# A change to a kernel

A Trainium2 kernel in raw Bass. Each change is traced through the code before it is run; then its result is given, and at the end why.

## The inputs

From the reference program:

~~~python
D_MODEL = 2048
BATCH = 1
SEQ = 256
DEPTH = 1
DEC_BATCH = 8
DEC_SEQ = 4
PAST_LEN = 2048
PAGE_SIZE = 128
HG_HEADS = 16
HG_DK = 128
HG_DV = 128
HG_CHUNK = 32
GDN_QK_HEADS = 16
GDN_V_HEADS = 32
GDN_DK = 128
GDN_DV = 128
GDN_CHUNK = 64
CONV_W = 4
D_FF = 4 * D_MODEL
NORM_EPS = 1e-6
HG_W = HG_HEADS * HG_DK
HG_VW = HG_HEADS * HG_DV
GDN_QK_W = GDN_QK_HEADS * GDN_DK
GDN_V_W = GDN_V_HEADS * GDN_DV
CONV_CH = 2 * GDN_QK_W + GDN_V_W
GDN_SCALE = GDN_DK ** -0.5
IN_SPLITS = (HG_W, HG_W, HG_VW, HG_VW, GDN_QK_W, GDN_QK_W, GDN_V_W, GDN_V_W, GDN_V_HEADS, GDN_V_HEADS, D_MODEL, D_MODEL)
N_IN = 4 * HG_W + 2 * GDN_QK_W + 2 * GDN_V_W + 2 * GDN_V_HEADS + 2 * D_MODEL
kernel_name = "hybrid_hgrn2_gdn_decoder_step"
_drawn_inputs = setup_inputs
def setup_inputs(seed: int = 0) -> dict:
    key = jax.random.key(seed)
    ks = jax.random.split(key, 24)
    f32 = jnp.float32
    def nrm(k, shape, scale):
        return jax.random.normal(k, shape, f32) * scale
    dt = jnp.exp(jax.random.uniform(ks[14], (DEPTH, GDN_V_HEADS), f32, math.log(1e-3), math.log(1e-1)))
    return {
        "x_prompt": nrm(ks[0], (BATCH, SEQ, D_MODEL), 1.0),
        "x_sample": nrm(ks[1], (DEC_BATCH, DEC_SEQ, D_MODEL), 1.0),
        "state_hgrn": nrm(ks[2], (DEPTH, DEC_BATCH, HG_HEADS, HG_DK, HG_DV), 0.5),
        "state_gdn": nrm(ks[3], (DEPTH, DEC_BATCH, GDN_V_HEADS, GDN_DK, GDN_DV), 0.1),
        "cache_conv": nrm(ks[4], (DEPTH, DEC_BATCH, CONV_W - 1, CONV_CH), 1.0),
        "c_prompt": nrm(ks[5], (BATCH, D_MODEL), 1.0),
        "c_sample": nrm(ks[6], (DEC_BATCH, D_MODEL), 1.0),
        "lb_logits": nrm(ks[7], (DEPTH + 1, HG_W), 0.1),
        "w_ada": nrm(ks[8], (DEPTH, D_MODEL, 6 * D_MODEL), 0.5 * D_MODEL ** -0.5),
        "b_ada": nrm(ks[9], (DEPTH, 6 * D_MODEL), 0.02),
        "norm_g": 1.0 + nrm(ks[10], (DEPTH, 4, D_MODEL), 0.02),
        "w_in": nrm(ks[11], (DEPTH, D_MODEL, N_IN), D_MODEL ** -0.5),
        "conv_w": nrm(ks[12], (DEPTH, CONV_W, CONV_CH), CONV_W ** -0.5),
        "A_log": jnp.log(jax.random.uniform(ks[13], (DEPTH, GDN_V_HEADS), f32, 1.0, 16.0)),
        "dt_bias": dt + jnp.log(-jnp.expm1(-dt)),
        "hg_norm_g": 1.0 + nrm(ks[15], (DEPTH, HG_DV), 0.02),
        "gdn_norm_g": 1.0 + nrm(ks[16], (DEPTH, GDN_DV), 0.02),
        "w_out_hg": nrm(ks[17], (DEPTH, HG_VW, D_MODEL), HG_VW ** -0.5),
        "w_out_gdn": nrm(ks[18], (DEPTH, GDN_V_W, D_MODEL), GDN_V_W ** -0.5),
        "w_o": nrm(ks[19], (DEPTH, D_MODEL, D_MODEL), D_MODEL ** -0.5),
        "w_up": nrm(ks[20], (DEPTH, D_MODEL, D_FF), D_MODEL ** -0.5),
        "w_down": nrm(ks[21], (DEPTH, D_FF, D_MODEL), D_FF ** -0.5),
    }
def setup_inputs(seed=0):
    import zlib
    import numpy as np
    out = dict(_drawn_inputs(seed))
    spreads = {}
    factors = {}
    for name, (base, spread) in spreads.items():
        noise = np.random.default_rng([zlib.crc32(name.encode()), seed]).standard_normal(out[name].shape)
        drawn = base * np.exp(spread * noise) if base else spread * noise
        out[name] = jnp.asarray(drawn.astype(out[name].dtype))
    for name, factor in factors.items():
        out[name] = (out[name] * factor).astype(out[name].dtype)
    return out
~~~

## The kernel

This version passes the check below. Parts that the changes do not touch are left out, as marked.

~~~python
from contextlib import ExitStack
import concourse.bass as bass
from concourse import mybir
F32 = mybir.dt.float32
F32R = mybir.dt.float32r
ALU = mybir.AluOpType
ACT = mybir.ActivationFunctionType
TABLE_SET = "natural_log_exp_and_others"
P = 128
RAW = 8
SPLIT = 4
PK = 4
AHEAD = 3
EPS = 1e-6
SIGNALS = (
# ... lines 16 to 18 left out
    "chunk_exp tab_made "
    "hi_made lo_made piece_used acc_free0 acc_free1 "
    "h_qexp h_qden h_qrec h_sc h_fden h_frec h_f h_k h_ln h_scan h_diff h_e h_decayed h_decayed_p "
# ... lines 22 to 28 stand in the diff
    "t_den t_out t_stored0 t_stored1 t_in0 t_in1 t_s2 t_s3 m_hi m_lo w_sum w_ss w_ln w_rs w_h w_hsq "
    "w_xin0 w_xin1 w_clear w_t2 w_xturned b_lo b_hi y_turned y_out y_stored"
).split()
# ... lines 32 to 38 stand in the diff
    "f_sq": "b_lo",
}
EARLIER = 16
def atleast0(count):
    return max(count, 0) if isinstance(count, int) else count
class At:
    def __init__(self, slab, n=0, slabs=0):
        self.slab0, self.n, self.slabs = slab, n, slabs
        self.piece0, self.pieces = 4 * slab, 4 * slabs
    def pieces_before(self, k):
        return self.piece0 + k + self.n * self.pieces
    def slot(self, k, ring):
        return (self.piece0 + k) % ring
    def loads_done(self, k):
        return 16 * ((self.piece0 + k) // RAW + 1) + self.n * (16 * self.pieces // RAW)
    def bank(self, slab):
        return (self.slab0 + slab) % 2
    def drained(self, slab):
        return (self.slab0 + slab) // 2 + self.n * (self.slabs // 2)
def hybrid_layer(nc, x_prompt, x_sample, state_hgrn, state_gdn, cache_conv, c_prompt, c_sample, lb_logits,
# ... lines 59 to 64 left out
    T = TP + NS
    KT = D // P
    HH = state_hgrn.shape[2]
    GH = state_gdn.shape[2]
    GJ = GH // 2
# ... lines 70 to 94 left out
    S_GA0 = S_H1 + 4 * (HH - 1)
    S_GA1 = S_GA0 + 4
# ... lines 97 to 99 left out
    HALF = GJ // 2
    S_WB1 = S_G1 + 6 * HALF
    S_G2 = S_WB1 + KT
    S_GB0 = S_G2 + 6 * (GJ - 1 - HALF)
    S_GB1 = S_GB0 + 6
# ... lines 105 to 112 left out
    with ExitStack() as ctx:
        def scoped(stack):
            def sb(name, shape, dt=F32):
                return stack.enter_context(nc.sbuf_tensor(name, shape, dt))
            return sb
        sb = scoped(ctx)
        sg = {n: ctx.enter_context(nc.semaphore(n)) for n in SIGNALS}
# ... lines 120 to 132 left out
        ones = sb("ones", [P, P])
# ... lines 134 to 141 left out
        pa = sb("pa", [P, 2, T])
        pb = sb("pb", [P, 2, T])
        tab = sb("tab", [P, GH, 27])
        with ExitStack() as front:
# ... lines 146 to 150 left out
            with ExitStack() as part:
# ... lines 152 to 165 left out
                bgT = sb("bgT", [P, 3, 2 * GH])
                gx = sb("gx", [P, 2, 2, GH])
                gxs = sb("gxs", [NS, NB, GH])
# ... lines 169 to 176 stand in the diff
                hX = sb("h_X", [P, 4, T])
                htok = sb("h_tok", [P, 4, P])
                htoks = sb("h_toks", [P, 2, P])
# ... lines 180 to 185 left out
                hsc = sb("h_sc", [P, 2])
        UW = 3 + TP + NB * (3 + TS)
        CW = UW - 3
        with ExitStack() as part:
# ... lines 190 to 192 left out
            gce = sb("g_ce", [P, UW])
# ... lines 194 to 202 left out
            gqp = sb("g_qp", [P, 3, 2, P])
# ... lines 204 to 236 left out
            gcw = sb("g_cw", [P, 4, 4])
# ... lines 238 to 254 left out
        acc = [ctx.enter_context(nc.psum_tensor(f"acc{i}", [P, 512], F32)) for i in range(2)]
# ... lines 256 to 259 left out
        def loop(eng, body, slab, slabs, count, apart=0):
            for n in range(apart):
                body(At(slab, n, slabs), n)
            with eng.Fori(apart, count) as n:
                body(At(slab, n, slabs), n)
# ... lines 265 to 272 left out
        def _(sp):
# ... lines 274 to 312 left out
            def pair(weights, row, off):
                def body(at, n):
                    for k in range(2):
                        slab(at, k, weights, row, off + k * P + n * (2 * P))
# ... lines 317 to 359 left out
            sp.wait_ge(sg["g_tail_stored"], 96 * GJ)
        M_WA, M_WB1, M_GB, M_WB2 = KT, 2 * KT, 3 * KT, 4 * KT
        @block.tensor
        def _(pe):
# ... lines 364 to 405 left out
            def products(at, k, hi, lo, between=None):
                bank = acc[at.bank(k)]
                pe.wait_ge(sg[f"acc_free{at.bank(k)}"], at.drained(k))
# ... lines 409 to 436 left out
            def hgrn_steps(s, n):
# ... lines 438 to 476 left out
                if s == 19:
                    pe.wait_ge(sg["h_sq"], n + 1)
                    mm(R[4][:, 0:T], ones[:, :], hsq[:, :], start=True, stop=True).then_inc(sg["h_ss"], 1)
# ... lines 480 to 487 left out
            def plain(hi, lo):
                def body(at, n):
                    for k in range(2):
                        products(at, k, hi, lo)
# ... lines 492 to 496 left out
            def delta_first(s, j):
# ... lines 498 to 503 left out
                if s == 42:
# ... lines 505 to 513 left out
                    last.then_inc(sg["g_turned"], 1)
# ... lines 515 to 517 left out
                if s == 45:
                    pe.wait_ge(sg["g_tokqk"], EARLIER + j + 1)
                    pe.wait_ge(sg["g_qp"], j + 1)
# ... lines 521 to 528 left out
                    last.then_inc(sg["g_qk_turned"], 1)
# ... lines 530 to 538 left out
            def delta_second(s, n, halos):
# ... lines 540 to 660 left out
                if s == 44:
# ... lines 662 to 664 left out
                    mm(R[4][:, 0:T], ones[:, :], gn1[:, 1, :], start=True, stop=True).then_inc(sg["g_oss"], 1)
# ... lines 666 to 672 left out
            def delta_body(first):
                def body(at, n):
                    def between(s):
                        delta_first(s, n + first + 1) if s < 40 else None
                        delta_second(s, n + first, n + first + 2)
                        delta_first(s, n + first + 1) if s >= 40 else None
                    for k in range(6):
                        products(at, k, ahi, alo, between)
# ... lines 681 to 694 left out
            def sum_channels(v):
                pe.wait_ge(sg["w_sum"], v * KT)
                mm(R[2][:, 0:T], ones[:, :], tsum[:, :], start=True, stop=True).then_inc(sg["w_ss"], 1)
# ... lines 698 to 731 left out
        def _(act):
# ... lines 733 to 736 left out
            f(ce[:, 0, 16:16 + P], R[3][:, P:2 * P], ACT.Exp, scale=-1.0).then_inc(sg["c_exp"], 1)
            act.wait_ge(sg["lb_diff"], 1)
            f(lbx[:, 2:4, :], lbx[:, 0:2, :], ACT.Exp).then_inc(sg["lb_exp"], 1)
# ... lines 740 to 746 left out
            f(xss[:, 1, :], xss[:, 0, :], ACT.Ln, scale=1.0 / D, bias=eps[:, :]).then_inc(sg["pro_act"], 1)
            act.wait_ge(sg["pro_act"], 4)
            f(xss[:, 2, :], xss[:, 1, :], ACT.Exp, scale=-0.5).then_inc(sg["x_rs"], 1)
            def ada(n):
                for k in range(2):
# ... lines 752 to 754 left out
                    f(modrow[:, k, :], acc[k][0:NC, :], ACT.Copy).then_inc(sg["ada_rows"], 1)
# ... lines 756 to 774 left out
            f(bg[0:GH, 1, :], acc[0][0:GH, 0:T], ACT.Exp, scale=-1.0).then_inc(sg["beta_exp"], 1)
# ... lines 776 to 778 left out
            f(bg[GH:2 * GH, 3, :], bg[GH:2 * GH, 2, :], ACT.Exp, scale=-1.0)
            f(bgc[GH:2 * GH, 2:3], bgc[GH:2 * GH, 1:2], ACT.Exp).then_inc(sg["soft_exp"], 1)
            act.wait_ge(sg["soft_den"], 1)
            f(bg[GH:2 * GH, 2, :], bg[GH:2 * GH, 4, :], ACT.Ln).then_inc(sg["soft_ln"], 1)
            act.wait_ge(sg["chunk_sums"], 1)
# ... lines 784 to 799 stand in the diff
                if s == 22:
                    act.wait_ge(sg["h_diff"], i + 1)
# ... lines 802 to 804 left out
                    f(hE[:, 0, :], hD[:, 0, :], ACT.Exp)
                    f(hE[:, 1, :], hD[:, 0, :], ACT.Exp, scale=-1.0)
                    f(hE[:, 2, :], hG[:, :], ACT.Exp)
                    f(hE[:, 3, :], hD[:, 1, :], ACT.Exp).then_inc(sg["h_e"], 1)
                if s == 24:
                    slab_done(at, 2)
                    act.wait_ge(sg["h_turned"], i)
# ... lines 812 to 819 stand in the diff
                    act.wait_ge(sg["h_o"], n)
                    f(htok[:, :, :], R[2][:, :].rearrange("p (a d) -> p a d", d=P), ACT.Copy)
# ... lines 822 to 826 left out
                if s == 20:
                    act.wait_ge(sg["h_ss"], n + 1)
                    act.wait_ge(sg["h_t1"], n)
                    f(hse[:, :], R[4][:, 0:T], ACT.Ln, scale=1.0 / P, bias=eps[:, :]).then_inc(sg["h_ssln"], 1)
                    act.wait_ge(sg["h_ssln"], n + 1)
                    f(hrs[:, :], hse[:, :], ACT.Exp, scale=-0.5).then_inc(sg["h_rs"], 1)
# ... lines 833 to 835 left out
            def hgrn(at, i, n):
                for s in range(33):
                    if s % 2 == 0 and s < 32:
                        split_hi(at, s // 2)
                    if n is not None:
                        hgrn_prev(s, n)
# ... lines 842 to 865 stand in the diff
            loop(act, only_hi, S_WA, 2, KT // 2)
            def delta_own(at, s, j):
                if s in (8, 16, 24, 32):
# ... lines 869 to 871 left out
                    src = acc[at.bank(k)]
                    f(gU[:, k, 3:3 + TP], src[:, 0:TP], ACT.Copy)
                    f(sample_of(gU[:, k, :], TS)[:, :, 3:], src[:, TP:T].rearrange("p (b t) -> p b t", t=TS),
                      ACT.Copy).then_inc(sg[f"acc_free{at.bank(k)}"], 1)
                if s in (12, 20, 28, 36):
                    k = (s - 12) // 8
                    act.wait_ge(sg["g_tap"], 4 * j + k + 1)
# ... lines 879 to 884 stand in the diff
                        m = P if a < 2 else NS
                        for k in range(2):
# ... lines 887 to 889 left out
                    f(gss[:, 1], gss[:, 0], ACT.Ln, bias=eps[:, :]).then_inc(sg["g_ssln"], 1)
                    act.wait_ge(sg["g_ssln"], EARLIER + j + 1)
                    f(gss[:, 2], gss[:, 1], ACT.Exp, scale=-0.5).then_inc(sg["g_rs"], 1)
                    act.wait_ge(sg["g_tail_turned"], j + 1)
                    act.wait_ge(sg["g_tail_stored"], 96 * j)
                    f(gto[:, :, :], R[6][0:27, :].rearrange("p (k d) -> p k d", d=P), ACT.Copy).then_inc(sg["g_tail_out"], 1)
                if s == 45:
# ... lines 897 to 899 left out
                    for a in range(3):
                        m = P if a < 2 else NS
                        for e in range(2):
                            last = f(gqp[0:m, a, e, :], gtq[0:m, a, :], ACT.Copy, scale=gsc[0:m, e, 3 + a:4 + a])
                    last.then_inc(sg["g_qp"], 1)
                if s == 46:
                    act.wait_ge(sg["g_qk_turned"], j + 1)
# ... lines 907 to 913 left out
                if s in (47, 48):
                    k = s - 47
                    slab_done(at, 4 + k)
# ... lines 917 to 922 stand in the diff
                    for a in range(2):
                        f(gGR[:, a].rearrange("p k e s -> p (k e s)"), R[2 + a][:, :], ACT.Exp)
                    f(gGRs[:, :].rearrange("p k e s -> p (k e s)"), R[5][0:NS, 0:128], ACT.Exp).then_inc(sg["g_ex"], 1)
# ... lines 926 to 932 left out
                if s == 12:
                    act.wait_ge(sg["g_uts"], EARLIER + n + 1)
                    f(gQW[:, :, :, 1, :], R[7][:, 0:2 * NS].rearrange("p (e b t) -> p e b t", e=2, t=TS), ACT.Copy,
                      scale=-1.0).then_inc(sg["g_qw"], 1)
# ... lines 937 to 943 left out
                if s == 28:
                    act.wait_ge(sg["g_w"], n + 1)
                    f(gPU[:, :, :], R[3][:, :].rearrange("p (q s) -> p q s", s=P), ACT.Copy, scale=-1.0).then_inc(sg["g_wcp"], 1)
# ... lines 947 to 960 left out
                if s == 44:
                    act.wait_ge(sg["g_oss"], n + 1)
                    act.wait_ge(sg["g_olo"], n)
                    for e in range(2):
                        f(gn2[:, e, :], (R[7], R[4])[e][:, 0:T], ACT.Ln, scale=1.0 / P, bias=eps[:, :]).then_inc(sg["g_ossln"], 1)
                    act.wait_ge(sg["g_ossln"], 2 * n + 2)
                    f(gn1[:, :, :], gn2[:, :, :], ACT.Exp, scale=-0.5).then_inc(sg["g_ors"], 1)
# ... lines 968 to 980 left out
            loop(act, lambda at, n: delta(at, n + 1, n, n), S_G1, 6, HALF, apart=1)
            def first_half(at, n):
                for k in range(2):
                    slab_hi(at, k)
                    slab_done(at, k)
                    act.wait_ge(sg[f"t_stored{k}"], 16 * (M_WB1 // 2 + n))
                    f(pb[:, k, :], acc[at.bank(k)][:, 0:T], ACT.Copy).then_inc(sg[f"acc_free{at.bank(k)}"], 1)
            loop(act, first_half, S_WB1, 2, KT // 2)
            loop(act, lambda at, n: delta(at, n + 1 + HALF, n + HALF, n), S_G2, 6, GJ - 1 - HALF)
            for s in range(49):
                if s % 2 == 0 and s < 48:
# ... lines 992 to 999 stand in the diff
                    act.wait_ge(sg["t_s3"], 2 * n + k + 1)
                    f(mhi[:, bass.ds(2 * n + k, 1), :].squeeze(1), tt[:, k, :], ACT.Copy).then_inc(sg["m_hi"], 1)
            loop(act, both, S_WB2, 2, KT // 2)
            def block_of(t, n, k):
                return t[:, bass.ds(2 * n + k, 1), :].squeeze(1)
            def mixed(at, n):
                for k in range(2):
# ... lines 1007 to 1009 left out
                    f(block_of(mix, n, k), acc[at.bank(k)][:, 0:T], ACT.Copy)
                    f(tt[:, k, :], acc[at.bank(k)][:, 0:T], ACT.Square).then_inc(sg[f"acc_free{at.bank(k)}"], 1)
            loop(act, mixed, S_WO, 2, KT // 2, apart=1)
            def norm(v):
                act.wait_ge(sg["w_ss"], v)
                act.wait_ge(sg["w_t1"], EARLIER + KT * (v - 1))
                f(tsum2[:, :], R[2][:, 0:T], ACT.Ln, scale=1.0 / D, bias=eps[:, :]).then_inc(sg["w_ln"], 1)
                act.wait_ge(sg["w_ln"], v)
                f(trs[:, :], tsum2[:, :], ACT.Exp, scale=-0.5).then_inc(sg["w_rs"], 1)
# ... lines 1019 to 1030 left out
            with act.Fori(0, FG) as g:
                with act.Fori(0, KT // 2) as n:
                    at = At(S_FF, n + g * KT, 2)
                    for k in range(2):
# ... lines 1035 to 1037 left out
                        f(tt[:, k, :], acc[at.bank(k)][:, 0:T], ACT.Relu).then_inc(sg[f"acc_free{at.bank(k)}"], 1)
# ... lines 1039 to 1044 left out
            def result_squares(n):
                for k in range(2):
                    for b in range(2):
                        act.wait_ge(sg[f"acc_free{At(S_END).bank(b)}"], At(S_END).drained(b))
# ... lines 1049 to 1060 left out
        def _(dve):
            ts, tt_, stt, rec = nc.vector.tensor_scalar, nc.vector.tensor_tensor, nc.vector.scalar_tensor_tensor, nc.vector.reciprocal
            copy = nc.vector.tensor_copy
            MUL, ADD, SUB = ALU.mult, ALU.add, ALU.subtract
# ... lines 1065 to 1093 left out
            ts(xs[:, :], xs[:, :], xss[0:NS, 2, 2:3], None, MUL).then_inc(sg["x_scaled"], 1)
            def ada(n):
                for k in range(2):
                    c = 2 * n + k
                    dve.wait_ge(sg["ada_turned"], c + 1)
                    tt_(mod[:, bass.ds(4 * c, 4), :], R[6 + k][:, 0:4 * NC].rearrange("p (q v) -> p q v", v=NC),
                        vec[:, 1, bass.ds(4 * c, 4)].unsqueeze(2).to_broadcast([P, 4, NC]), ADD).then_inc(sg["ada_free"], 1)
# ... lines 1101 to 1107 left out
            def modulate(out, src, scale, shift, inner, last):
# ... lines 1109 to 1111 left out
                tt_(so, ss_, scale(1), MUL).then_inc(sg[inner[0]], 1)
                dve.wait_ge(sg[inner[0]], inner[1])
                tt_(so, so, shift(1), ADD).then_inc(sg[last], 1)
# ... lines 1115 to 1129 left out
            def slab_lo(at, k):
                for q in range(4):
                    split_lo(at, 4 * k + q)
            def drained(at, k):
                dve.wait_ge(sg[f"acc_free{at.bank(k)}"], at.drained(k) + 1)
# ... lines 1135 to 1142 left out
            ts(bg[hi2, 1, :], acc[0][hi2, 0:T], bgc[hi2, 0:1], None, ADD).then_inc(sg["acc_free0"], 1)
            dve.wait_ge(sg["acc_free0"], 1)
            dve.wait_ge(sg["soft_exp"], 2)
            ts(bg[hi2, 4, :], bg[hi2, 3, :], 1.0, None, ADD).then_inc(sg["soft_den"], 1)
            dve.wait_ge(sg["soft_ln"], 1)
            step(ts(bg[hi2, 3, :], bg[hi2, 1, :], 0.0, None, ALU.max))
            step(tt_(bg[hi2, 4, :], bg[hi2, 3, :], bg[hi2, 2, :], ADD))
            ts(bg[hi2, 0, :], bg[hi2, 4, :], bgc[hi2, 2:3], -1.0, MUL, MUL).then_inc(sg["bg_made"], 1)
# ... lines 1151 to 1153 left out
            for a in range(2):
                for c in range(2):
                    ts(gx[:, a, c, :], bgT[:, a, GH:2 * GH], cm64[:, c:c + 1], None, MUL)
            for b in range(NB):
                last = ts(gxs[:, b, :], bgT[0:NS, 2, GH:2 * GH], cm4[:, b:b + 1], None, MUL)
# ... lines 1159 to 1176 left out
                p_, s_ = ap[:, 0:TP].rearrange("p (c t) -> p c t", t=HC), ap[:, TP:T].rearrange("p (b t) -> p b t", t=TS)
                kp, ks = (HC // 2, TS // 2) if which == "middle" else (HC - 1, TS - 1)
                return (p_[:, :, kp:kp + 1].to_broadcast([P, NHC, HC]), s_[:, :, ks:ks + 1].to_broadcast([P, NB, TS]))
# ... lines 1180 to 1191 stand in the diff
                    silu(at, 0, i, "q", hq[:, :])
                    copy(hsc[:, :], lbt[:, i, :] if isinstance(i, int) else lbt[:, bass.ds(i, 1), :].squeeze(1)).then_inc(sg["h_sc"], 1)
# ... lines 1194 to 1205 stand in the diff
                    dve.wait_ge(sg["h_ln"], i + 1)
                    nc.vector.tensor_tensor_scan(hG[:, :], reset[:, :], hlf[:, :], 0.0, MUL, ADD).then_inc(sg["h_scan"], 1)
                    dve.wait_ge(sg["h_scan"], i + 1)
                    g_, mid, end = by_chunk(hG), at_chunk(hG, "middle"), at_chunk(hG, "end")
# ... lines 1210 to 1214 left out
                if s == 23:
# ... lines 1216 to 1218 left out
                    tt_(hX[:, 0, :], hq[:, :], hE[:, 0, :], MUL)
                    tt_(hX[:, 1, :], hk[:, :], hE[:, 1, :], MUL).then_inc(sg["h_decayed"], 1)
                if s == 32:
                    silu(at, 3, i, "g", hsg[:, :])
            def hgrn_prev(at, s, n):
# ... lines 1224 to 1229 left out
                if s == 10:
# ... lines 1231 to 1233 left out
                    for c in range(NHC):
# ... lines 1235 to 1237 left out
                        else:
                            dve.wait_ge(sg["h_step"], 8 * n + c)
                            end = c * HC + HC - 1
                            stt(hS[:, c, :], hS[:, c - 1, :], hE[:, 2, end:end + 1], add, MUL, ADD).then_inc(sg["h_step"], 1)
                    dve.wait_ge(sg["h_s0"], 16 * (n + 1))
                    for b in range(NB):
                        end = TP + b * TS + TS - 1
                        stt(hSn[:, b, :], hS0[:, b, :], hE[:, 2, end:end + 1], R[2 + b // 4][:, (b % 4) * P:(b % 4 + 1) * P],
                            MUL, ADD).then_inc(sg["h_new"], 1)
                if s == 21:
# ... lines 1248 to 1251 left out
                    dve.wait_ge(sg[f"acc_free{at.bank(1)}"], at.drained(1))
                    tt_(hof[:, :], ht1[:, :], hsg[:, :], MUL).then_inc(sg["h_out"], 1)
                if s == 24:
                    dve.wait_ge(sg["h_ohi"], n + 1)
                    o_, h_ = (olo[:, n, :], ohi[:, n, :]) if isinstance(n, int) else \
                        (olo[:, bass.ds(n, 1), :].squeeze(1), ohi[:, bass.ds(n, 1), :].squeeze(1))
                    tt_(o_, hof[:, :], h_.bitcast(F32), SUB).then_inc(sg["h_olo"], 1)
            def hgrn(at, i, n):
                for s in range(33):
                    if s % 2 == 0 and s < 32:
                        split_lo(at, s // 2)
                    if n is not None:
                        hgrn_prev(at, s, n)
# ... lines 1265 to 1289 stand in the diff
                    dve.wait_ge(sg[f"t_in{k}"], 16 * n + 16)
                    dve.wait_ge(sg[f"t_stored{k}"], 16 * (M_WA // 2 + n))
                    dve.wait_ge(sg["piece_used"], at.pieces_before(4 * k + 4))
                    tt_(pb[:, k, :], acc[at.bank(k)][:, 0:T], pa[:, k, :], MUL).then_inc(sg[f"acc_free{at.bank(k)}"], 1)
            loop(dve, gated, S_WA, 2, KT // 2)
            drained(At(S_WA, KT // 2 - 1, 2), 0)
            drained(At(S_WA, KT // 2 - 1, 2), 1)
# ... lines 1297 to 1305 left out
            def delta_own(at, s, j):
                if s == 0:
                    for k, (first, mul, size) in enumerate(((0, 1, 1), (GJ, 1, 1), (2 * GJ, 2, 2))):
                        src = taps[:, :, first + j * mul:first + j * mul + size] if isinstance(j, int) else \
                            taps[:, :, bass.ds(first + j * mul, size)]
                        last = copy(gcw[:, k:k + size, :].rearrange("p b a -> p a b"), src)
                    last.then_inc(sg["g_cw"], 1)
                    dve.wait_ge(sg["g_halo_turned"], j + 1)
                    copy(sample_of(gU[:, :, :], 0)[:, :, :, 0:3], R[7][:, 0:96].rearrange("p (c b s) -> p c b s", c=4, b=NB)
                         ).then_inc(sg["g_halo"], 1)
                if s in (10, 18, 26, 34):
                    k = (s - 10) // 8
                    drained(at, k)
                    dve.wait_ge(sg["g_cw"], EARLIER + j + 1)
                    dve.wait_ge(sg["g_halo"], j + 1)
                    dve.wait_ge(sg["g_cexp"], 4 * j + k)
                    dve.wait_ge(sg["g_c"], 4 * j + k)
                    dve.wait_ge(sg["g_z"], 2 * j)
                    ts(gca[:, 0:CW], gU[:, k, 0:CW], gcw[:, k, 0:1], None, MUL).then_inc(sg["g_part"], 1)
                    for a in range(1, 4):
                        dve.wait_ge(sg["g_part"], EARLIER + 3 * (4 * j + k) + a)
                        stt(gca[:, 0:CW], gU[:, k, a:a + CW], gcw[:, k, a:a + 1], gca[:, 0:CW], MUL,
                            ADD).then_inc(sg["g_part" if a < 3 else "g_tap"], 1)
# ... lines 1329 to 1338 stand in the diff
                    tt_(gC[:, k, TP:T].rearrange("p (b t) -> p b t", t=TS), sample_of(gca[:, :], TS)[:, :, 0:TS],
                        sample_of(gce[:, :], TS)[:, :, 0:TS], MUL).then_inc(sg["g_c"], 1)
# ... lines 1341 to 1350 left out
                if s == 44:
                    dve.wait_ge(sg["g_rs"], EARLIER + j + 1)
                    dve.wait_ge(sg["g_sc"], EARLIER + j + 1)
                    dve.wait_ge(sg["g_qk_turned"], j)
                    for a in range(3):
                        m, bank = (P if a < 2 else NS), (R[2], R[3], R[5])[a]
                        ts(gtq[0:m, a, :], bank[0:m, 0:P], gss[0:m, 2, a, 0:1], QSCALE, MUL, MUL)
                        last = ts(gtk[0:m, a, :], bank[0:m, P:2 * P], gss[0:m, 2, a, 1:2], None, MUL)
                    last.then_inc(sg["g_tokqk"], 1)
                    for a in range(3):
                        m, bank = (P if a < 2 else NS), (R[2], R[3], R[5])[a]
                        for e in range(2):
                            last = ts(gbv[0:m, a, e, :], bank[0:m, (2 + e) * P:(3 + e) * P], gsc[0:m, e, a:a + 1], None, MUL)
                    last.then_inc(sg["g_tokv"], 1)
                if s in (47, 48):
# ... lines 1366 to 1379 stand in the diff
                    dve.wait_ge(sg["g_kk"], EARLIER + n + 1)
                    dve.wait_ge(sg["g_lev"], 6 * n)
# ... lines 1382 to 1408 left out
                if s == 15:
                    dve.wait_ge(sg["g_qws"], n + 1)
                    tt_(guTs[:, :, :].rearrange("p e (b t) -> p e b t", t=TS), R[7][:, 64:128].rearrange("p (e b t) -> p e b t", e=2, t=TS),
                        gqws[:, :, :, 1, :], ADD).then_inc(sg["g_vt"], 1)
                if s in (20, 26):
# ... lines 1414 to 1416 left out
                    for a in range(2):
                        h_ = gS0[:, e, 4 * a:4 * a + 4, :]
                        last = tt_(h_, h_, R[4 + a][:, :].rearrange("p (b v) -> p b v", v=P), ADD)
                    last.then_inc(sg["g_snew"], 1)
                if s in (30, 34, 38, 41):
# ... lines 1422 to 1426 left out
                    for e in range(2):
# ... lines 1428 to 1430 left out
                        else:
                            last = stt(gS[:, c, e, :], gS[:, c - 1, e, :], gsc[:, e, 15 + c:16 + c], add, MUL, ADD)
                    last.then_inc(sg["g_st"], 1)
                if s == 42:
                    dve.wait_ge(sg["g_ocp"], EARLIER + n + 1)
                    for e in range(2):
                        last = tt_(go[:, e, TP:T].rearrange("p (b t) -> p b t", t=TS),
                                   (R[7], R[4])[e][:, TP:T].rearrange("p (b t) -> p b t", t=TS), gqws[:, e, :, 0, :], ADD)
# ... lines 1439 to 1455 left out
                        split_lo(at, s // 2)
            dve.wait_ge(sg["g_zero"], 1)
# ... lines 1458 to 1475 stand in the diff
                for k in range(2):
                    slab_lo(at, k)
# ... lines 1478 to 1480 left out
                    tt_(tu[:, k, :], acc[at.bank(k)][:, 0:T], tin[:, k, 1, :], ADD).then_inc(sg[f"acc_free{at.bank(k)}"], 1)
                    drained(at, k)
                    tt_(tu[:, k, :], tu[:, k, :], tin[:, k, 2, :], MUL).then_inc(sg["t_s2"], 1)
                    dve.wait_ge(sg["t_s2"], m + 1)
                    tt_(tt[:, k, :], tu[:, k, :], tin[:, k, 0, :], ADD).then_inc(sg["t_s3"], 1)
# ... lines 1486 to 1488 left out
            loop(dve, both, S_WB2, 2, KT // 2)
# ... lines 1490 to 1493 left out
            def add_square(total, k):
                dve.wait_ge(sg["w_sum"], total)
                tt_(tsum[:, :], tsum[:, :], tt[:, k, :], ADD).then_inc(sg["w_sum"], 1)
            dve.wait_ge(sg["w_clear"], 1)
            def mixed(at, n):
                for k in range(2):
                    slab_lo(at, k)
                    drained(at, k)
                    add_square(2 * n + k, k)
            loop(dve, mixed, S_WO, 2, KT // 2, apart=1)
# ... lines 1504 to 1506 left out
            def residual(n):
                for k in range(2):
# ... lines 1509 to 1520 left out
                    tt_(rs_, us, xsm, ADD).then_inc(sg["w_h"], 1)
# ... lines 1522 to 1527 left out
            def feed_input(n):
                for k in range(2):
# ... lines 1530 to 1541 left out
                    tt_(us, is_, wide(sh_), ADD).then_inc(sg["b_tmp"], 1)
# ... lines 1543 to 1547 left out
            with dve.Fori(0, FG) as g:
                with dve.Fori(0, KT // 2) as n:
                    at = At(S_FF, n + g * KT, 2)
                    for k in range(2):
                        slab_lo(at, k)
                        drained(at, k)
# ... lines 1554 to 1559 left out
                with dve.Fori(0, KT // 2) as n:
                    at = At(S_FF, n + g * KT + KT // 2, 2)
                    for k in range(2):
                        slab_lo(at, k)
                        dve.wait_ge(sg["piece_used"], at.pieces_before(4 * k + 4))
                        dve.wait_ge(sg[f"acc_free{at.bank(k)}"], at.drained(k))
                        mb = block_of(mix, n, k)
                        tt_(mb, mb, acc[at.bank(k)][:, 0:T], ADD).then_inc(sg[f"acc_free{at.bank(k)}"], 1)
# ... lines 1568 to 1572 left out
            def result_rows(n):
                for k in range(2):
# ... lines 1575 to 1585 left out
                    tt_(us, is_, rs_, ADD).then_inc(sg["w_h"], 1)
            repeat(dve, result_rows, KT // 2)
        @block.gpsimd
        def _(pool):
            pt, ps = nc.gpsimd.tensor_tensor, nc.gpsimd.tensor_scalar
            MUL, SUB = ALU.mult, ALU.subtract
# ... lines 1592 to 1646 left out
            def decayed(i):
# ... lines 1648 to 1651 left out
                pt(hX[:, 3, :], hk[:, :], hE[:, 3, :], MUL).then_inc(sg["h_decayed_p"], 1)
# ... lines 1653 to 1672 left out
            def save(t, j, k):
                pool.dma_start(scratch(t, j), pb[:, k, :]).then_inc(sg[f"t_stored{k}"], 16)
            def saved(blocks):
                for k in range(2):
                    pool.wait_ge(sg[f"t_stored{k}"], 8 * blocks)
            with pool.Fori(0, KT // 2) as n:
                for k in range(2):
                    pool.wait_ge(sg["t_out"], 2 * n + k + 1)
                    save(gate_d, 2 * n + k, k)
            saved(KT)
            def load_gate(j, k):
                pool.dma_start(pa[:, k, :], scratch(gate_d, j)).then_inc(sg[f"t_in{k}"], 16)
            for k in range(2):
                pool.wait_ge(sg[f"acc_free{At(S_WA).bank(k)}"], At(S_WA).drained(k))
                load_gate(k, k)
            with pool.Fori(1, KT // 2) as n:
                at = At(S_WA, n, 2)
                for k in range(2):
                    pool.wait_ge(sg[f"acc_free{at.bank(k)}"], at.drained(k))
                    save(merged_d, 2 * n - 2 + k, k)
                    load_gate(2 * n + k, k)
            for k in range(2):
                at = At(S_WA + KT - 2)
                pool.wait_ge(sg[f"acc_free{at.bank(k)}"], at.drained(k) + 1)
                save(merged_d, KT - 2 + k, k)
            cols = ((0, 1, 1), (GJ, 1, 1), (2 * GJ, 2, 2))
            def conv_cols(t, j, c):
                first, mul, size = cols[c]
# ... lines 1701 to 1708 left out
            def store_tail(j, and_state=False):
# ... lines 1710 to 1712 left out
                for c in range(3):
                    pool.dma_start(conv_cols(conv_prompt[0, 0], j, c), gto[0:3, places[c], :]).then_inc(sg["g_tail_stored"], 16)
                    pool.dma_start(conv_cols(conv_sample[0].rearrange("b s c -> (b s) c"), j, c), gto[3:27, places[c], :]
                                   ).then_inc(sg["g_tail_stored"], 16)
# ... lines 1717 to 1810 left out
            with pool.Fori(0, KT // 2) as n:
                at = At(S_WB1, n, 2)
                for k in range(2):
                    pool.wait_ge(sg[f"acc_free{at.bank(k)}"], at.drained(k) + 1)
# ... lines 1815 to 1818 left out
            def save_gates(first, count):
                for k in range(first, first + count):
                    pool.wait_ge(sg["t_out"], KT + k + 1)
# ... lines 1822 to 1827 left out
            with pool.Fori(3, KT // 2) as n:
                for k in range(2):
                    pool.wait_ge(sg["t_out"], KT + 2 * n + k + 1)
# ... lines 1831 to 1872 left out
~~~

## The check

Each version is built for the chip and then run in the instruction-level simulator with its race detector on. The run must end, and the outputs must be finite and agree with the reference within bounds. A version can fail by a data race, a semaphore race, a deadlock, NaN or inf, wrong values, a read of memory that it has not written, or a refusal by the build. The simulator fills memory that was never written with NaN and refuses most reads of bytes that still belong to an earlier tile.

## Change 1, to the kernel above

~~~diff
--- before.py
+++ after.py
@@ -22,7 +22,7 @@
     "h_gexp h_gden h_grec h_turned h_at h_tok h_spread h_ds h_step h_s0 h_new h_o h_sq h_ss h_ssln h_rs "
     "h_t1 h_out h_ohi h_olo h_stored "
     "g_zero g_cc g_halo_turned g_halo g_tap g_cexp g_c g_tail g_tail_turned g_tail_out "
-    "g_tail_stored g_turned g_qp g_qk_turned "
+    "g_tail_stored g_turned g_qp g_cw g_part g_qk_turned "
     "g_attn g_lev g_t1 g_pu g_pucp g_ut g_unew g_tnew g_w g_vn g_ds g_st g_ws "
     "g_qw g_sw g_qws g_vtt g_vns g_vx g_dss g_s0 g_sdec g_snew g_o g_osq g_oss g_ossln "
     "g_ors g_ohi g_olo g_zexp g_z g_stored g_stored_s "
@@ -32,7 +32,7 @@
 COUNTS_ON = {
     "g_d": "h_turned", "g_kk": "h_ds", "g_l1": "h_ss", "g_uts": "h_o", "g_ss": "h_qexp", "g_ssln": "h_ln",
     "g_rs": "h_gexp", "g_qkt": "h_tok", "g_qpt": "h_sq", "g_ex": "h_ssln", "g_wcp": "h_rs", "g_ocp": "h_e",
-    "g_cw": "h_qden", "g_part": "h_qrec", "g_cden": "h_gden", "g_crec": "h_grec", "g_zden": "h_fden",
+    "g_cden": "h_gden", "g_crec": "h_grec", "g_zden": "h_fden",
     "g_zrec": "h_frec", "g_sc": "h_sc", "g_tokv": "h_f", "g_tokqk": "h_k", "g_a": "h_scan", "g_qkm": "h_diff",
     "g_u1": "h_decayed", "g_oadd": "h_at", "g_ot1": "h_t1", "g_out": "h_out", "g_gr": "h_spread",
     "g_tokd": "h_decayed_p", "g_vt": "h_olo", "f_hi": "m_hi", "f_lo": "m_lo", "w_t1": "t_s3", "b_tmp": "t_s2",
@@ -169,8 +169,8 @@
                 bgs = sb("bgs", [P, 576])
             with ExitStack() as part:
                 sb = scoped(part)
-                hq, hf, hk, hlf, hG, hi_, he, hden, hsg, hse = (sb(f"h_{n}", [P, T]) for n in
-                                                                ("q", "f", "k", "lf", "G", "i", "e", "den", "sg", "se"))
+                hq, hf, hk, hlf, hG, hi_, he, hsg, hse = (sb(f"h_{n}", [P, T]) for n in
+                                                                ("q", "f", "k", "lf", "G", "i", "e", "sg", "se"))
                 hsq, hrs, ht1, hof = (sb(f"h_{n}", [P, T]) for n in ("sq", "rs", "t1", "of"))
                 hD = sb("h_D", [P, 2, T])
                 hE = sb("h_E", [P, 4, T])
@@ -784,16 +784,24 @@
             f(bgs[:, 0:128], R[5][:, 0:128], ACT.Exp)
             f(bgs[0:NS, 128:192], R[5][0:NS, 128:192], ACT.Exp)
             f(bgs[:, 192:576], R[3][:, 0:384], ACT.Exp).then_inc(sg["chunk_exp"], 1)
+            def sigmoid(buf, out, exp_done, log_done, result):
+                act.wait_ge(*exp_done)
+                f(buf, buf, ACT.Ln, bias=ones[:, 0:1]).then_inc(log_done[0], 1)
+                act.wait_ge(*log_done)
+                f(out, buf, ACT.Exp, scale=-1.0).then_inc(result, 1)
             def hgrn_own(at, s, i):
                 if s == 8:
                     slab_done(at, 0)
-                    act.wait_ge(sg["h_gden"], i)
+                    act.wait_ge(sg[f"acc_free{at.bank(1)}"], at.drained(1))
                     f(he[:, :], acc[at.bank(0)][:, 0:T], ACT.Exp, scale=-1.0).then_inc(sg["h_qexp"], 1)
+                    sigmoid(he[:, :], he[:, :], (sg["h_qexp"], i + 1), (sg["h_qden"], i + 1), sg["h_qrec"])
                 if s == 16:
                     slab_done(at, 1)
-                    act.wait_ge(sg["h_qden"], i + 1)
+                    act.wait_ge(sg[f"acc_free{at.bank(0)}"], at.drained(0) + 1)
                     f(he[:, :], acc[at.bank(1)][:, 0:T], ACT.Exp,
                       scale=-1.0).then_inc(sg[f"acc_free{at.bank(1)}"], 1)
+                    sigmoid(he[:, :], he[:, :], (sg[f"acc_free{at.bank(1)}"], at.drained(1) + 1), (sg["h_fden"], i + 1),
+                            sg["h_frec"])
                 if s == 19:
                     act.wait_ge(sg["h_f"], i + 1)
                     f(hlf[:, :], hf[:, :], ACT.Ln).then_inc(sg["h_ln"], 1)
@@ -812,8 +820,9 @@
                     f(hi_[:, :], acc[at.bank(2)][:, 0:T], ACT.Copy).then_inc(sg[f"acc_free{at.bank(2)}"], 1)
                 if s == 32:
                     slab_done(at, 3)
-                    act.wait_ge(sg["h_fden"], i + 1)
+                    act.wait_ge(sg["h_f"], i + 1)
                     f(he[:, :], acc[at.bank(3)][:, 0:T], ACT.Exp, scale=-1.0).then_inc(sg["h_gexp"], 1)
+                    sigmoid(he[:, :], he[:, :], (sg["h_gexp"], i + 1), (sg["h_gden"], i + 1), sg["h_grec"])
             def hgrn_prev(s, n):
                 if s == 1:
                     act.wait_ge(sg["h_turned"], n + 1)
@@ -842,24 +851,27 @@
                     hgrn_own(at, s, i)
             hgrn(At(S_H0), 0, None)
             loop(act, lambda at, n: hgrn(at, n + 1, n), S_H1, 4, HH - 1, apart=1)
-            def gate(at, k, g):
+            def gate(at, k, g, pairs):
                 slab_done(at, k)
                 act.wait_ge(sg["t_out"], atleast0(g - 1))
                 f(pa[:, k % 2, :], acc[at.bank(k)][:, 0:T], ACT.Exp,
                   scale=-1.0).then_inc(sg[f"acc_free{at.bank(k)}"], 1)
+                act.wait_ge(sg[f"t_stored{k % 2}"], 16 * pairs)
+                sigmoid(pa[:, k % 2, :], pb[:, k % 2, :], (sg[f"acc_free{at.bank(k)}"], at.drained(k) + 1),
+                        (sg["t_den"], g + 1), sg["t_out"])
             for s in range(33):
                 if s % 2 == 0 and s < 32:
                     split_hi(At(S_GA0), s // 2)
                 hgrn_prev(s, HH - 1)
                 if s % 8 == 0 and s > 0:
-                    gate(At(S_GA0), s // 8 - 1, s // 8 - 1)
-            def gates(first):
+                    gate(At(S_GA0), s // 8 - 1, s // 8 - 1, (s // 8 - 1) // 2)
+            def gates(first, m0):
                 def body(at, n):
                     for k in range(2):
                         slab_hi(at, k)
-                        gate(at, k, first + 2 * n + k)
+                        gate(at, k, first + 2 * n + k, m0 // 2 + n)
                 return body
-            loop(act, gates(4), S_GA1, 2, (KT - 4) // 2)
+            loop(act, gates(4, 4), S_GA1, 2, (KT - 4) // 2)
             def only_hi(at, n):
                 for k in range(2):
                     slab_hi(at, k)
@@ -879,6 +891,8 @@
                     act.wait_ge(sg["g_z"], 2 * j)
                     act.wait_ge(sg["g_c"], 4 * j + k)
                     f(gce[:, 0:CW], gca[:, 0:CW], ACT.Exp, scale=-1.0).then_inc(sg["g_cexp"], 1)
+                    m = 4 * j + k + 1
+                    sigmoid(gce[:, 0:CW], gce[:, 0:CW], (sg["g_cexp"], m), (sg["g_cden"], EARLIER + m), sg["g_crec"])
                 if s == 43:
                     act.wait_ge(sg["g_turned"], j + 1)
                     for a in range(3):
@@ -917,6 +931,8 @@
                     act.wait_ge(sg["g_c"], 4 * j + 4)
                     act.wait_ge(sg["g_z"], 2 * j + k)
                     f(gce[:, 0:T], acc[at.bank(4 + k)][:, 0:T], ACT.Exp, scale=-1.0).then_inc(sg["g_zexp"], 1)
+                    m = 2 * j + k + 1
+                    sigmoid(gce[:, 0:T], gce[:, 0:T], (sg["g_zexp"], m), (sg["g_zden"], EARLIER + m), sg["g_zrec"])
             def delta_prev(s, n, slot):
                 if s == 0:
                     act.wait_ge(sg["g_d"], EARLIER + n + 1)
@@ -992,8 +1008,8 @@
                     split_hi(At(S_GB0), s // 2)
                 delta_prev(s, GJ - 1, HALF - 1)
                 if s % 8 == 0 and s > 0:
-                    gate(At(S_GB0), s // 8 - 1, KT + s // 8 - 1)
-            loop(act, gates(KT + 6), S_GB1, 2, (KT - 6) // 2)
+                    gate(At(S_GB0), s // 8 - 1, KT + s // 8 - 1, M_GB // 2 + (s // 8 - 1) // 2)
+            loop(act, gates(KT + 6, M_GB + 6), S_GB1, 2, (KT - 6) // 2)
             def both(at, n):
                 for k in range(2):
                     slab_hi(at, k)
@@ -1180,12 +1196,8 @@
             def by_chunk(ap):
                 return ap[:, 0:TP].rearrange("p (c t) -> p c t", t=HC), ap[:, TP:T].rearrange("p (b t) -> p b t", t=TS)
             def silu(at, k, i, name, out):
-                dve.wait_ge(sg[f"h_{name}exp"], i + 1)
-                ts(hden[:, :], he[:, :], 1.0, None, ADD).then_inc(sg[f"h_{name}den"], 1)
-                dve.wait_ge(sg[f"h_{name}den"], i + 1)
-                rec(hden[:, :], hden[:, :]).then_inc(sg[f"h_{name}rec"], 1)
                 dve.wait_ge(sg[f"h_{name}rec"], i + 1)
-                tt_(out, acc[at.bank(k)][:, 0:T], hden[:, :], MUL).then_inc(sg[f"acc_free{at.bank(k)}"], 1)
+                tt_(out, acc[at.bank(k)][:, 0:T], he[:, :], MUL).then_inc(sg[f"acc_free{at.bank(k)}"], 1)
             def hgrn_own(at, s, i):
                 if s == 9:
                     dve.wait_ge(sg["h_decayed_p"], i)
@@ -1194,12 +1206,8 @@
                 if s == 17:
                     drained(at, 1)
                     dve.wait_ge(sg["h_sc"], i + 1)
-                    drained(at, 0)
-                    ts(hden[:, :], he[:, :], 1.0, None, ADD).then_inc(sg["h_fden"], 1)
-                    dve.wait_ge(sg["h_fden"], i + 1)
-                    rec(hden[:, :], hden[:, :]).then_inc(sg["h_frec"], 1)
                     dve.wait_ge(sg["h_frec"], i + 1)
-                    ts(hf[:, :], hden[:, :], hsc[:, 1:2], hsc[:, 0:1], MUL, ADD).then_inc(sg["h_f"], 1)
+                    ts(hf[:, :], he[:, :], hsc[:, 1:2], hsc[:, 0:1], MUL, ADD).then_inc(sg["h_f"], 1)
                     dve.wait_ge(sg["h_f"], i + 1)
                     ts(hk[:, :], hf[:, :], -1.0, 1.0, MUL, ADD).then_inc(sg["h_k"], 1)
                 if s == 20:
@@ -1265,25 +1273,14 @@
                     hgrn_own(at, s, i)
             hgrn(At(S_H0), 0, None)
             loop(dve, lambda at, n: hgrn(at, n + 1, n), S_H1, 4, HH - 1, apart=1)
-            def gate(at, k, g, pairs):
-                drained(at, k)
-                ts(pa[:, k % 2, :], pa[:, k % 2, :], 1.0, None, ADD).then_inc(sg["t_den"], 1)
-                dve.wait_ge(sg["t_den"], g + 1)
-                dve.wait_ge(sg[f"t_stored{k % 2}"], 16 * pairs)
-                rec(pb[:, k % 2, :], pa[:, k % 2, :]).then_inc(sg["t_out"], 1)
             for s in range(33):
                 if s % 2 == 0 and s < 32:
                     split_lo(At(S_GA0), s // 2)
                 hgrn_prev(At(S_GA0), s, HH - 1)
-                if s % 8 == 0 and s > 0:
-                    gate(At(S_GA0), s // 8 - 1, s // 8 - 1, (s // 8 - 1) // 2)
-            def gates(first, m0):
-                def body(at, n):
-                    for k in range(2):
-                        slab_lo(at, k)
-                        gate(at, k, first + 2 * n + k, m0 // 2 + n)
-                return body
-            loop(dve, gates(4, 4), S_GA1, 2, (KT - 4) // 2)
+            def only_lo(at, n):
+                for k in range(2):
+                    slab_lo(at, k)
+            loop(dve, only_lo, S_GA1, 2, (KT - 4) // 2)
             def gated(at, n):
                 for k in range(2):
                     slab_lo(at, k)
@@ -1329,10 +1326,6 @@
                 if s in (13, 21, 29, 37):
                     k = (s - 13) // 8
                     m = 4 * j + k + 1
-                    dve.wait_ge(sg["g_cexp"], m)
-                    ts(gce[:, 0:CW], gce[:, 0:CW], 1.0, None, ADD).then_inc(sg["g_cden"], 1)
-                    dve.wait_ge(sg["g_cden"], EARLIER + m)
-                    rec(gce[:, 0:CW], gce[:, 0:CW]).then_inc(sg["g_crec"], 1)
                     dve.wait_ge(sg["g_crec"], EARLIER + m)
                     dve.wait_ge(sg["g_turned"], j)
                     tt_(gC[:, k, 0:TP], gca[:, 0:TP], gce[:, 0:TP], MUL)
@@ -1366,14 +1359,11 @@
                     k = s - 47
                     m = 2 * j + k + 1
                     dve.wait_ge(sg["g_zexp"], m)
-                    ts(gce[:, 0:T], gce[:, 0:T], 1.0, None, ADD).then_inc(sg["g_zden"], 1)
-                    dve.wait_ge(sg["g_zden"], EARLIER + m)
-                    rec(gce[:, 0:T], gce[:, 0:T]).then_inc(sg["g_zrec"], 1)
-                    dve.wait_ge(sg["g_zrec"], EARLIER + m)
                     dve.wait_ge(sg["g_c"], 4 * j + 4)
                     dve.wait_ge(sg["g_z"], 2 * j + k)
                     copy(gca[:, 0:T], acc[at.bank(4 + k)][:, 0:T]).then_inc(sg[f"acc_free{at.bank(4 + k)}"], 1)
                     drained(at, 4 + k)
+                    dve.wait_ge(sg["g_zrec"], EARLIER + m)
                     tt_(gz[:, k, :], gca[:, 0:T], gce[:, 0:T], MUL).then_inc(sg["g_z"], 1)
             def delta_prev(s, n, slot):
                 if s == 3:
@@ -1458,18 +1448,13 @@
             dve.wait_ge(sg["tab_made"], 1)
             delta(At(S_G0), 0, None, None)
             loop(dve, lambda at, n: delta(at, n + 1, n, n), S_G1, 6, HALF, apart=1)
-            def only_lo(at, n):
-                for k in range(2):
-                    slab_lo(at, k)
             loop(dve, only_lo, S_WB1, 2, KT // 2)
             loop(dve, lambda at, n: delta(at, n + 1 + HALF, n + HALF, n), S_G2, 6, GJ - 1 - HALF)
             for s in range(49):
                 if s % 2 == 0 and s < 48:
                     split_lo(At(S_GB0), s // 2)
                 delta_prev(s, GJ - 1, HALF - 1)
-                if s % 8 == 0 and s > 0:
-                    gate(At(S_GB0), s // 8 - 1, KT + s // 8 - 1, M_GB // 2 + (s // 8 - 1) // 2)
-            loop(dve, gates(KT + 6, M_GB + 6), S_GB1, 2, (KT - 6) // 2)
+            loop(dve, only_lo, S_GB1, 2, (KT - 6) // 2)
             def block_of(t, n, k):
                 return t[:, bass.ds(2 * n + k, 1), :].squeeze(1)
             def both(at, n):
~~~

### Trace

1. The diff, in order.
- `SIGNALS` gains `g_cw` and `g_part` as semaphores of their own.
- `COUNTS_ON` loses `"g_cw": "h_qden", "g_part": "h_qrec"`.
- SBUF `hden` ([P, T]) goes.
- ACT gains `sigmoid(buf, out, exp_done, log_done, result)`: Ln with bias `ones[:, 0:1]`, then Exp with scale -1.
- ACT `hgrn_own` at s = 8, 16, 32: waits changed, `sigmoid` on `he`, semaphores `h_qden/qrec`, `h_fden/frec`, `h_gden/grec`.
- ACT `gate`/`gates`: a `pairs` argument, a wait on `t_stored`, `sigmoid` from `pa` to `pb`, increments of `t_den`, `t_out`.
- ACT `delta_own`: `sigmoid` on `gce` after `g_cexp` and after `g_zexp`.
- ACT second gate phase: new arguments.
- DVE `silu`, the forget gate at s = 17, `gate`, `gates` and the conv and z paths lose their `ts` and `rec`; `only_lo` moves up.

2. Arithmetic of the new form. exp(-ln(1 + e)), with e = exp(-x), equals 1/(1 + e), the old reciprocal. Can it give NaN? For large e the Ln is large and the Exp goes to 0. Ln and Exp both lie in `natural_log_exp_and_others`, named by `TABLE_SET`. The shipped exp error is on the order of 100 ULP, about 1e-5 relative. The Ln error is not measured in the skill, but the kernel already uses Ln in `hlf` and the norms. `ones` is a [P, P] F32 tensor, so `ones[:, 0:1]` is a legal per-partition bias. Its fill is on a left-out line.

3. `he` in the HGRN stage. At s = 8 ACT waits `acc_free{bank(1)} >= at.drained(1)`. With i = 1, slab 3 of head 0 has the same bank parity as slab 1, and its free is the `tt_` of `silu(at, 3, i, "g", ...)`, which reads `he`. So the overwrite follows that last read. Exp increments `h_qexp`; `sigmoid` waits i + 1, Ln increments `h_qden`, ACT waits i + 1, Exp increments `h_qrec`. DVE waits `h_qrec >= i + 1` before `tt_(out, acc..., he...)`. Each read after write on ACT has its semaphore.

4. s = 16. ACT waits `acc_free{bank(0)} >= at.drained(0) + 1`, which is that same `tt_`, so `he` is free. The Exp increments `acc_free{bank(1)}`, and `sigmoid` waits `at.drained(1) + 1` on it. Could another drain of that bank meet the wait? The next slab in the bank is only filled after PE waits for this free, so no. DVE waits `h_frec >= i + 1` and reads `he`, then increments `h_f`. At s = 32 ACT waits `h_f >= i + 1` before overwriting. The removed `drained(at, 0)` guarded `hden`, which is gone. The stage closes for i = 0, 1 and 15.

5. Bank use at s = 8. Do ACT and DVE read the same accumulator together? ACT's Exp finishes before `h_qexp`, then Ln and Exp run, then `h_qrec`; only then does DVE read the bank. For slab 3 the order is the same by `h_gexp`, `h_gden`, `h_grec`. No collision.

6. First gate phase. ACT g = 0: `t_out >= 0`, Exp into `pa[:, 0]`, then `t_stored0 >= 0`, Ln with `t_den` reaching 1, Exp into `pb[:, 0]` with `t_out` reaching 1. g = 2 uses the same slot: `t_out >= 1` says gate 0 has finished with `pa`; `t_stored0 >= 16` says the pool store of `pb[:, 0]` has landed. At g = 15 the call has `m0 // 2 + n` = 2 + 5 = 7 pairs, so `t_stored1 >= 112`, seven earlier stores. Pool waits `t_out` before each `save`. The counts agree. DVE now only splits there; `only_lo` is defined before both of its uses.

7. Second gate phase: M_GB = 48, pairs from 24, KT/2 = 8 stores in each of three earlier phases per slot, so 24 before it. `t_den` reaches g + 1 with g = 16 onwards: 16 increments came from phase one, so 17 is met by the first Ln of this phase. No fault there.

8. Shared counters that stay shared. `g_cden` counts on `h_gden`: 16 heads leave it at 16, and the wait is `EARLIER + m` with m = 1, so 17, met by the Ln of `gce`. `g_crec` on `h_grec`, `g_zden` on `h_fden` and `g_zrec` on `h_frec` follow the same pattern. HH = 16 equals `EARLIER`, so these offsets stand for the head stage's increments.

9. Now the two separated names. Is the offset still right? The increment is `last.then_inc(sg["g_cw"], 1)` at s = 0, once per pair j. The wait in DVE `delta_own` at s = 10, unchanged by the diff, is `dve.wait_ge(sg["g_cw"], EARLIER + j + 1)`. Before, `g_cw` counted on `h_qden`, 16 from the heads plus 1 for j = 0, making 17. Now `sg` makes `g_cw` from `SIGNALS` with no entry in `COUNTS_ON`. `h_qden` is incremented separately by ACT and adds nothing to it. At j = 0, s = 10, the value is 1 and the wait wants 17.

10. Could further `g_cw` increments arrive? The printed increment is DVE's own, once per j, and the next lies behind this wait in the same DVE program. The HGRN stage increments `h_qden`, not `g_cw`. So DVE stops at its first tap. The mapping code after `sg = {...}` is left out, but the removed entry leaves it nothing printed to alias.

11. `g_part` has the same fault: `EARLIER + 3 * (4 * j + k) + a` wants 17 at j = k = 0, a = 1, while one `ts` has given 1. It is reached later than `g_cw`.

12. What the stop does to others. ACT at s = 12 waits `g_tap >= 1`, made only by the stopped DVE. DVE also makes no more low splits, so PE lacks weight pieces and the accumulators are not drained. Nothing is left to move `g_cw`.

13. Remaining paths. In the conv path DVE waits `g_crec` before reading `gce`, and ACT waits `g_c >= 4j + k` and `g_z >= 2j` before rewriting it. In the z path ACT waits `g_c >= 4j + 4` and `g_z >= 2j + k`; DVE waits `g_zexp` before its accumulator copy, so the ACT bank read is finished, and `g_zrec` before the multiply. Both close.

14. Space falls by one [P, T] buffer. Two semaphores are added; the skill gives 256 per core, and the full list is partly left out, so the total cannot be formed.

15. Weighing. The HGRN and gate stages close, with no race found before the delta stage. The `g_cw` wait for 17 against a reachable 1 is certain on every schedule at j = 0, before `g_part`. The forecast is a hang in the first delta block; a semaphore-limit refusal is the remaining lesser possibility.

Verdict before the run: it deadlocks (chance of passing: 3 in 100).

### Result

The version deadlocked.

~~~text
DeadlockException: Deadlock detected!
simulate(): machine quiescent with 40 timeline(s) still parked — deadlock:
  core 0 I-12636: parked on SemWait { wait: SyncWait { sync_type: semaphore, id: 143, ant_name: Some("h_sc"), wait_mode: sem_ge_imm, wait_value: Some(17), wait_reg: None }, receive_overhead_ns: 8 }
  core 0 I-2658: parked on SemWait { wait: SyncWait { sync_type: semaphore, id: 136, ant_name: Some("lo_made"), wait_mode: sem_ge_imm, wait_value: Some(397), wait_reg: None }, receive_overhead_ns: 29 }
~~~

## Trying a fix

Steps 9 and 11 found this: `g_cw` and `g_part` start at 0, but their waits keep `EARLIER`. The shown waits, `h_sc` for 17 (the counter behind `g_sc`) and `lo_made` for 397, fit work behind the stopped DVE. Both offsets must go; the separate names stay.

~~~diff
--- before.py
+++ after.py
@@ -1314,5 +1314,5 @@
                     k = (s - 10) // 8
                     drained(at, k)
-                    dve.wait_ge(sg["g_cw"], EARLIER + j + 1)
+                    dve.wait_ge(sg["g_cw"], j + 1)
                     dve.wait_ge(sg["g_halo"], j + 1)
                     dve.wait_ge(sg["g_cexp"], 4 * j + k)
@@ -1321,5 +1321,5 @@
                     ts(gca[:, 0:CW], gU[:, k, 0:CW], gcw[:, k, 0:1], None, MUL).then_inc(sg["g_part"], 1)
                     for a in range(1, 4):
-                        dve.wait_ge(sg["g_part"], EARLIER + 3 * (4 * j + k) + a)
+                        dve.wait_ge(sg["g_part"], 3 * (4 * j + k) + a)
                         stt(gca[:, 0:CW], gU[:, k, a:a + CW], gcw[:, k, a:a + 1], gca[:, 0:CW], MUL,
                             ADD).then_inc(sg["g_part" if a < 3 else "g_tap"], 1)
~~~

At j = 0 the `g_cw` wait becomes 1, met by the copy at s = 0. Each channel slab adds three to `g_part`, so its waits want exactly the next 1 and 2. No semaphore or buffer is added. What remains is a fault hidden behind the stop: ACT now waits for stores in the second gate phase, whose pool side is partly left out, and the new sigmoid's error. Both look smaller than the cured fault. Chance of passing: 85 in 100.

The patched version passed the check.

The two waits that the deadlock message shows are on neither `g_cw` nor `g_part`. The pass bears out the `g_cw` offset as the stop, and the `g_part` offset is a second stop behind it by the code. The pass shows no further fault; the patched version was not run on a chip. The patch cures the fault and gives up nothing. No run tested the `g_part` line alone. The forecast's "exactly the next 1 and 2" is false: `for a in range(1, 4)` asks for 1, 2 and 3 on the first slab, and 3 comes from the `stt` with a = 2.

## Why change 1 failed

A wait must be reachable from the increments of its own semaphore; this rule comes from the code. Before the change, the entries in `COUNTS_ON` protected these lines: the 16 heads had already raised both shared counters by 16 before the first pair began, so `EARLIER` was the right offset.

A chip would hang as well, since nothing printed can raise `g_cw` past 1 while DVE waits (not run).

The trace in hindsight. The forecast was right. Step 9 decided it, and step 11 found the same slip in `g_part`; the patched version mends both. Recounted: 112 in step 6, 24 pairs in step 7, and 17 in steps 8, 9 and 11 hold.

Step 6 is false in "DVE now only splits there": in the S_GA0 loop DVE still runs `hgrn_prev(At(S_GA0), s, HH - 1)`. Step 6 also says "both of its uses" of `only_lo`, but there are three: the loops over S_GA1, S_WB1 and S_GB1. The definition stands before all of them. The verdict depends on neither.

Steps 2, 10 and 14 touched left-out lines: the fill of `ones`, the mapping code and the semaphore total. The deadlock speaks against a mapping of both `g_cw` to `h_qden` and `g_part` to `h_qrec`, which would have met both waits for 17. The pass of the patched version settles the fill and the semaphore total for the check, and so the doubt about accuracy in step 2.

To carry over. When a signal that shared another's semaphore gets its own, recompute every wait on it, since an offset such as `EARLIER` stood for increments that the new semaphore never receives.
